# A change to a kernel

A Trainium2 kernel in raw Bass. Each change is traced through the code before it is run; then its result is given, and at the end why.

## The inputs

From the reference program:

~~~python
D_MODEL = 1024
BATCH = 1
SEQ = 256
DEPTH = 4
DEC_BATCH = 8
DEC_SEQ = 4
PAST_LEN = 256
PAGE_SIZE = 128
N_MIXERS = 3
N_A = (DEPTH + 2) // 3
N_B = (DEPTH + 1) // 3
N_C = DEPTH // 3
D_FF = 2816
NORM_EPS = 1e-6
RWKV_HEAD_DIM = 64
RWKV_HEADS = D_MODEL // RWKV_HEAD_DIM
RWKV_DECAY_LORA = 64
RWKV_AAA_LORA = 64
RWKV_MV_LORA = 32
RWKV_GATE_LORA = 160
RWKV_LNX_EPS = 64e-5
DIFF_HEADS = 8
DIFF_HEAD_DIM = 64
DIFF_E = 2 * DIFF_HEAD_DIM
DIFF_WIDTH = DIFF_HEADS * DIFF_E
SUBLN_EPS = 1e-5
Q_BLOCK = 128
REL_BUCKETS = 32
REL_MAX_EXACT = 16
REL_MAX_DIST = 128
GDN_HEADS = 8
GDN_DK = 128
GDN_DV = 128
GDN_CONV = 4
GDN_CHUNK = 64
GDN_QKV = GDN_HEADS * (2 * GDN_DK + GDN_DV)
GDN_IN = GDN_QKV + GDN_HEADS * GDN_DV + 2 * GDN_HEADS
kernel_name = 'hybrid_rwkv7_diffattn_gdn_macaron_step'
~~~

The reference program's inputs, by name, type and shape:

~~~text
x_prompt: float32 [1, 256, 1024]
x_sample: float32 [8, 4, 1024]
state_rwkv_wkv: float32 [2, 8, 16, 64, 64]
state_rwkv_shift: float32 [2, 8, 1024]
cache_attn_k: float32 [1, 20, 128, 8, 128]
cache_attn_v: float32 [1, 20, 128, 8, 128]
state_gdn: float32 [1, 8, 8, 128, 128]
state_gdn_conv: float32 [1, 8, 3, 3072]
page_table: int32 [8, 2]
norm_w: float32 [4, 3, 1024]
final_norm_w: float32 [1024]
ffn_w_gate: float32 [4, 2, 1024, 2816]
ffn_w_up: float32 [4, 2, 1024, 2816]
ffn_w_down: float32 [4, 2, 2816, 1024]
rwkv_mu: float32 [2, 6, 1024]
rwkv_w_rkv: float32 [2, 3, 1024, 1024]
rwkv_w_o: float32 [2, 1024, 1024]
rwkv_w0: float32 [2, 1024]
rwkv_w1: float32 [2, 1024, 64]
rwkv_w2: float32 [2, 64, 1024]
rwkv_a0: float32 [2, 1024]
rwkv_a1: float32 [2, 1024, 64]
rwkv_a2: float32 [2, 64, 1024]
rwkv_g1: float32 [2, 1024, 160]
rwkv_g2: float32 [2, 160, 1024]
rwkv_k_k: float32 [2, 1024]
rwkv_k_a: float32 [2, 1024]
rwkv_r_k: float32 [2, 16, 64]
rwkv_lnx_w: float32 [2, 1024]
rwkv_lnx_b: float32 [2, 1024]
rwkv_v0: float32 [1, 1024]
rwkv_v1: float32 [1, 1024, 32]
rwkv_v2: float32 [1, 32, 1024]
attn_w_qkv: float32 [1, 1024, 3072]
attn_w_o: float32 [1, 1024, 1024]
attn_lambda: float32 [1, 4, 64]
attn_subln_w: float32 [1, 128]
rel_bias: float32 [32, 8]
gdn_w_in: float32 [1, 1024, 4112]
gdn_conv_w: float32 [1, 4, 3072]
gdn_a_log: float32 [1, 8]
gdn_dt_bias: float32 [1, 8]
gdn_norm_w: float32 [1, 128]
gdn_w_o: float32 [1, 1024, 1024]
~~~

## The kernel

This version passes the check below. Parts that the changes do not touch are left out, as marked.

~~~python
import math
import numpy as np
import concourse.bass as bass
from concourse import mybir
from contextlib import ExitStack
D = 1024
SEQ = 256
DEC_B, DEC_T = 8, 4
NS = DEC_B * DEC_T
NT = SEQ + NS
CH = D // 128
DFF = 2816
# ... lines 13 to 15 left out
SLOTS = 4
# ... lines 17 to 21 left out
TOK_TILES = [(0, 128), (128, 128), (256, NS)]
RH = 16
DE = 64
RC = 64
NCHUNK = SEQ // RC
LADDER = 6
GH = 8
GROUP = 4
LEVELS = 7
def constant_table():
    m = np.arange(128)[:, None]
    n = np.arange(128)[None, :]
    parts, at = {}, 0
    cols = []
    def put(name, a):
        nonlocal at
        a = np.asarray(a, np.float32)
        full = np.zeros((128, a.shape[1]), np.float32)
        full[:a.shape[0]] = a
        cols.append(full)
        parts[name] = (at, at + a.shape[1])
        at += a.shape[1]
# ... lines 44 to 46 left out
    m64, n64 = m % RC, np.arange(RC)[None, :]
# ... lines 48 to 50 left out
    for i in range(1, LADDER):
        b = 2 ** i
        put(f"block{i}", (m64 // b == n64 // b + 1) & (m64 // b % 2 == 1))
    put("strict4", ((n > m) & (m // DEC_T == n // DEC_T))[:NS, :NS])
    put("incl4", ((n >= m) & (m // DEC_T == n // DEC_T))[:NS, :NS])
# ... lines 56 to 61 stand in the diff
    put("reset", np.broadcast_to(reset, (128, NT)))
    put("strict128", n > m)
    put("incl128", n >= m)
    put("after128", n < m)
# ... lines 66 to 84 left out
def attention_constants():
    parts, cols, at = {}, [], 0
    def put(name, a):
        nonlocal at
        full = np.zeros((128, a.shape[1]), np.float32)
        full[:a.shape[0]] = a
        cols.append(full)
        parts[name] = (at, at + a.shape[1])
        at += a.shape[1]
# ... lines 94 to 105 left out
    for r in range(4):
        own = (2 * r + row // 64)[:, None] == (np.arange(NS) // DEC_T)[None, :]
# ... lines 108 to 113 left out
def program(nc, t, stages):
# ... lines 115 to 119 left out
    with ctx:
        def sb(name, shape, dt=f32):
            return ctx.enter_context(nc.sbuf_tensor(name, shape, dt))
        def sem(name):
            return ctx.enter_context(nc.semaphore(name))
        x = sb("x", [128, CH, NT])
        h = sb("h", [128, CH, NT])
        ring = sb("ring", [128, SLOTS, 4096])
        work_at = nc.sbuf_base
        work = sb("work", [128, 12, CH, NT])
# ... lines 130 to 145 left out
        def const(name, p=128, n=None):
            a, b = CONST_COLS[name]
            return consts[0:p, a:b if n is None else a + n]
        ident = const("ident")
# ... lines 150 to 152 left out
        bank = [ctx.enter_context(nc.psum_tensor(f"bank{i}", [128, 512], f32)) for i in range(8)]
# ... lines 154 to 161 left out
        half_done = sem("half_done")
# ... lines 163 to 179 left out
        def vec(ap2d, n):
            at = len(rows)
# ... lines 182 to 206 left out
        def lora_units(j):
            kq = "(k q) n -> q k n"
            first = [(0, 128, 8, 64, t["rwkv_w1"][j].rearrange(kq, q=128)),
# ... lines 210 to 246 left out
        def W(i):
            return work[:, i]
        def by_feature(at):
            return prm[:, at:at + CH].unsqueeze(2).broadcast_to([128, CH, NT])
        R_, K_, V_, SW_, XX_, GATE_, BONUS_, XM0_, XM1_, A_, SV_, LORA_ = range(12)
# ... lines 252 to 304 stand in the diff
        shift_transposed = sem("shift_transposed")
        last_cols_ready = sem("last_cols_ready")
# ... lines 307 to 309 left out
        v_stored = sem("v_stored")
# ... lines 311 to 317 left out
        kk_ssq = sem("kk_ssq")
        kk_rms = sem("kk_rms")
# ... lines 320 to 330 stand in the diff
        x_ready = sem("x_ready")
        y_raw = sem("y_raw")
        y_ready = sem("y_ready")
        xy_raw = sem("xy_raw")
        rhs_raw = sem("rhs_raw")
        rhs_ready = sem("rhs_ready")
# ... lines 337 to 350 stand in the diff
        mean_raw = sem("mean_raw")
        centered = sem("centered")
# ... lines 353 to 359 left out
        state_out_ready_dve = sem("state_out_ready_dve")
        prompt_state_stored = sem("prompt_state_stored")
        chunk_tok_raw = sem("chunk_tok_raw")
        chunk_tok_ready = sem("chunk_tok_ready")
        chunk_a_raw = sem("chunk_a_raw")
# ... lines 365 to 368 left out
        so_raw = sem("so_raw")
        st_new_raw = sem("st_new_raw")
# ... lines 371 to 376 left out
            def after(s_, n=1):
                seen[s_] = seen.get(s_, 0) + n
                eng.wait_ge(s_, seen[s_])
# ... lines 380 to 456 left out
        sdiff_ready = ue_ready
        so2_raw = sem("so2_raw")
# ... lines 459 to 464 stand in the diff
        chunk_u_ready = pageT_ready_act
# ... lines 466 to 553 left out
        at = 0
# ... lines 555 to 610 left out
        def _(pe):
# ... lines 612 to 660 left out
            def rwkv(s, j):
# ... lines 662 to 717 left out
                for c in range(CH):
                    after(kk_squared)
                    nc.tensor.matmul(bank[c][:, 0:NT], blk64, W(LORA_)[:, c, :], start=True, stop=True).then_inc(kk_ssq, 1)
                for c in range(CH):
                    after(rk_ready)
                    after(kk_rms)
                    nc.tensor.matmul(bank[c][:, 0:NT], blk64, W(BONUS_)[:, c, :], start=True, stop=True).then_inc(rk_sum, 1)
                after(mixed_ready)
                for c in range(NCHUNK):
                    chunk_matrices(c)
                    if c:
# ... lines 729 to 738 stand in the diff
                for c in range(CH):
# ... lines 740 to 766 stand in the diff
                    nc.tensor.matmul(bank[c][:, 0:NT], blk64, W(PI_)[:, c, :], start=True, stop=True).then_inc(var_raw, 1)
                after(sd_ready, 8)
                after(og_ready, 8)
                square(b + 8, W(O_), 0, lambda d: None)
            def ladder(tn, levels, NL, Xm, XT, Ym, x_half=0, between=lambda k: None):
                after(xt_start)
                for e in range(2):
                    for q in range(2):
                        last = nc.tensor.transpose(bank[(4, 7)[e]][0:tn, 128 * q:128 * q + tn], XT[0:tn, 2 * e + q, 0:tn],
                                                   ident[0:tn, 0:tn])
                    last.then_inc(x0_raw, 1)
                between(0)
                for l in range(1, levels):
                    after(nl_ready)
                    for e in range(2):
                        after(x_ready)
                        for q in range(2):
                            i = 2 * e + q
                            last = nc.tensor.matmul(bank[(4, 7)[e]][0:tn, 128 * q:128 * q + tn], NL[0:tn, (l - 1) % NL.shape[1], i, 0:tn],
                                                    Xm[0:tn, i, 0:tn], start=True, stop=True)
                        last.then_inc(y_raw, 1)
                    for e in range(2):
                        after(y_ready)
                        for q in range(2):
                            i = 2 * e + q
                            if l < levels - 1:
                                c = 256 * x_half + 128 * q
                                nc.tensor.matmul(bank[5 + e][0:tn, c:c + tn], XT[0:tn, i, 0:tn], Ym[0:tn, i, 0:tn],
                                                 start=True, stop=True)
                            c = 256 * (1 - x_half) + 128 * q
                            last = nc.tensor.matmul(bank[5 + e][0:tn, c:c + tn], Ym[0:tn, i, 0:tn],
                                                    XT[0:tn, i, 0:tn], start=True, stop=True)
                        last.then_inc(xy_raw, 1)
                    between(l)
                after(x_ready, 2)
# ... lines 802 to 885 left out
            def chunk_output(c, g):
# ... lines 887 to 890 left out
                for q in range(4):
                    hp = 4 * g + q
                    for i in range(3):
                        for r in HALVES:
                            nc.tensor.matmul(bank[OS_BANK[g]][r, 64 * q:64 * q + 64],
                                             (T64, RU, v)[i][r, hp, :],
                                             (W(RT_)[r, hp, t], a[r, hp, 0, 0:64], a[r, hp, 1, 0:64])[i],
                                             start=(i == 0), stop=(i == 2), skip_group_check=True)
                    for i in range(2):
                        for r in HALVES:
# ... lines 901 to 951 stand in the diff
                pe.wait_ge(h_ready, 8 * (s + 1))
# ... lines 953 to 963 left out
                for i, (t0, tn) in enumerate(TOK_TILES):
                    for w, (src, raw, ready) in enumerate(((1, ktok_raw, ktok_ready), (2, vtok_raw, vtok_ready))):
# ... lines 966 to 970 left out
                        last.then_inc(raw, 1)
# ... lines 972 to 1182 left out
            for s, (kind, n) in enumerate(stages):
# ... lines 1184 to 1194 left out
                if kind == "ffn":
# ... lines 1196 to 1199 left out
                    with pe.Fori(0, 2) as i:
                        for j in range(4):
                            half = j % 2
# ... lines 1203 to 1223 left out
        def _(act):
# ... lines 1225 to 1233 left out
            def high_part(u, e):
                raw, k = weight_piece(u, e)
# ... lines 1236 to 1238 left out
            def rwkv(s, j):
# ... lines 1240 to 1274 left out
                nc.scalar.activation(W(AT_), W(XX_), ACT.Exp).then_inc(p_prev_ready, 1)
                for c in range(NCHUNK):
                    for a in range(3):
                        after(chunk_tok_raw)
                        nc.scalar.copy(tok[c % 2][a][:, :, :].rearrange("p c n -> p (c n)"), bank[TOK_BANK[a]][:, :]).then_inc(chunk_tok_ready, 1)
# ... lines 1280 to 1282 left out
                    for l in range(LADDER - 1):
                        for g in range(2):
                            after(inv_raw)
                            nc.scalar.copy(both[:, 4 * g:4 * g + 4].rearrange("p c w n -> p (c w n)"), bank[X_BANK[g]][:, :]).then_inc(inv_ready, 1)
# ... lines 1287 to 1289 left out
                    for g in range(2):
                        after(inv_raw)
                        nc.scalar.copy(XTfin[:, 4 * g:4 * g + 4, :],
# ... lines 1293 to 1311 stand in the diff
                for c in range(CH):
# ... lines 1313 to 1318 stand in the diff
                    for e in range(2):
                        after(y_raw)
                        nc.scalar.copy(Ym[0:tn, 2 * e:2 * e + 2, 0:tn], pairs((4, 7)[e])[0:tn, 0, :, 0:tn]).then_inc(y_ready, 1)
                    between(l)
            def chunk_rhs(g):
                after(chunk_r_raw)
                nc.scalar.copy(RU[:, 4 * g:4 * g + 4, :].rearrange("p c n -> p (c n)"), bank[RU_BANK[g]][:, 0:256]).then_inc(chunk_r_ready, 1)
# ... lines 1326 to 1348 stand in the diff
                    for d in range(8):
                        act.wait_ge(half_done, HD(b + 2 * i + d // 4, d % 4 // 2 + 1))
                        nc.scalar.activation(W(dst)[:, d, :], bank[d][:, 0:NT], ACT.Copy,
# ... lines 1352 to 1355 left out
                nc.scalar.copy(fbias, bank[0][0:AH, 0:FN]).then_inc(fb_ready, 1)
                after(sbias_raw)
                nc.scalar.copy(sbias[:, :], bank[1][:, 0:SK]).then_inc(sbias_ready, 1)
# ... lines 1359 to 1524 left out
        def _(dve):
# ... lines 1526 to 1549 left out
            def link(ins):
                steps[0] += 1
                ins.then_inc(dve_step, 1)
                dve.wait_ge(dve_step, steps[0])
            V = nc.vector
            TT = nc.vector.tensor_tensor
            def rwkv(s, j):
# ... lines 1557 to 1623 left out
                TT(W(BT_), W(BT_), W(PI_), ALU.mult).then_inc(mixed_ready, 1)
                for c in range(NCHUNK):
                    for k in range(4):
                        after(chunk_a_raw)
                        TT(amat[c % 2][:, 2 * k:2 * k + 2].rearrange("p c k n -> p (c k) n"),
                           bank[A_BANK[k]][:, :].rearrange("p (m n) -> p m n", n=128),
                           causal64.unsqueeze(1).broadcast_to([128, 4, 128]), ALU.mult).then_inc(chunk_a_ready, 1)
                        if k % 2:
                            dve.wait_ge(chunk_a_ready, 4 * NCHUNK * j + 4 * c + k + 1)
                            heads = slice(2 * k - 2, 2 * k + 2)
                            link(TT(Yc[:, heads], amat[c % 2][:, heads, 0, 64:128], first64.unsqueeze(1).broadcast_to([128, 4, 64]), ALU.mult))
                            TT(Yc[:, heads], Yc[:, heads], ident64.unsqueeze(1).broadcast_to([128, 4, 64]), ALU.add).then_inc(inv_start, 1)
                    for l in range(1, LADDER):
                        for g in range(2):
                            after(invy_raw)
                            TT(Yc[:, 4 * g:4 * g + 4], bank[Y_BANK[g]][:, 0:256].rearrange("p (c n) -> p c n", n=64),
# ... lines 1640 to 1670 stand in the diff
                for c in range(CH):
                    after(sd_ready)
                    link(V.reciprocal(W(PI_)[:, c, :], W(PI_)[:, c, :]))
                    link(TT(W(O_)[:, c, :], W(O_)[:, c, :], W(PI_)[:, c, :], ALU.mult))
                    lw, lb = LNW + 8 * j + c, LNB + 8 * j + c
# ... lines 1676 to 1683 stand in the diff
                    dve.wait_ge(half_done, HD(unit + c // 4, c % 4 // 2 + 1))
                    TT(x[:, c, :], x[:, c, :], bank[c][:, 0:NT], ALU.add).then_inc(x_updated, 1)
            def ladder(tn, levels, nt, Xboth, t_at=1, between=lambda k: None):
                many = lambda a: a.unsqueeze(1).broadcast_to([tn, GROUP, tn])
                xt = Xboth[0:tn, t_at, :, 0:tn]
                link(TT(xt, nt, many(const("level0", tn, tn)), ALU.mult))
                TT(xt, xt, many(const("ident", tn, tn)), ALU.add).then_inc(xt_start, 1)
                for e in range(2):
                    after(x0_raw)
                    V.tensor_copy(Xboth[0:tn, 1 - t_at, 2 * e:2 * e + 2, 0:tn], pairs((4, 7)[e])[0:tn, 0, :, 0:tn]).then_inc(x_ready, 1)
                between(0)
                for l in range(1, levels):
                    w = slice(0, 2) if l < levels - 1 else slice(t_at, t_at + 1)
                    for e in range(2):
                        after(xy_raw)
                        both = Xboth[0:tn, w, 2 * e:2 * e + 2, 0:tn]
                        TT(both, both, pairs(5 + e)[0:tn, w, :, 0:tn], ALU.add).then_inc(x_ready, 1)
                    between(l)
            def chunk_output(c, g):
                heads = slice(4 * g, 4 * g + 4)
                after(chunk_os_raw)
# ... lines 1705 to 1730 stand in the diff
                link(TT(lamw[:, 0, :], lamw[:, 0, :], lamw[:, 1, :], ALU.mult))
# ... lines 1732 to 1997 left out
        def _(pool):
            pool.dma_start(consts[:, :], t["consts"]).then_inc(consts_in, 16)
            for i in range(3):
                t0, tn = TOK_TILES[i]
# ... lines 2002 to 2010 left out
            def rwkv_loads(s, j):
                pool.wait_ge(x_updated, 8 * (s + 1))
                pool.dma_start(shift_rows, t["state_rwkv_shift"][j]).then_inc(shift_in, 16)
                if j:
                    pool.wait_ge(v_stored, 16)
                    pool.dma_start(W(BONUS_), vfirst_dram).then_inc(vfirst_in, 16)
            def rwkv(s, j):
# ... lines 2018 to 2020 left out
                pool.dma_start(t["rwkv_shift_s"][j], shift_out[1:9, :]).then_inc(shift_out_stored, 16)
# ... lines 2022 to 2048 stand in the diff
                    if l > depth:
                        after(y_raw, 2)
                    nc.gpsimd.tensor_tensor(NL[0:tn, (l - 1) % depth, :, 0:tn], nt,
                                            const(f"level{l}", tn, tn).unsqueeze(1).broadcast_to([tn, GROUP, tn]), ALU.mult)\
                      .then_inc(nl_ready, 1)
                after(y_raw, 2 * min(levels - 1, depth))
            def attention_loads(s):
                pool.wait_ge(x_updated, 8 * (s + 1))
                pool.dma_start(acon, t["attn_consts"]).then_inc(attn_in, 16)
                pool.dma_start(lamw.rearrange("p a n -> p (a n)"),
                               t["attn_lambda"][0].rearrange("a n -> (a n)").unsqueeze(0).broadcast_to([128, 256])).then_inc(attn_in, 16)
                pool.dma_start(rel_ext[0:BUCKETS], t["rel_bias"]).then_inc(attn_in, 16)
                pool.dma_start(page_ids[:, :], t["page_table"].rearrange("b g -> (b g)").unsqueeze(0)).then_inc(page_ids_in, 16)
# ... lines 2062 to 2073 left out
            def attention(s):
# ... lines 2075 to 2081 left out
                for i, (t0, tn) in enumerate(TOK_TILES):
                    for w, (name, ready) in enumerate((("attn_k", ktok_ready), ("attn_v", vtok_ready))):
                        after(ready)
                        if i < 2:
                            dst = t[name + "_p"][0, 0, t0:t0 + tn].rearrange("t h e -> t (h e)")
                        else:
                            dst = t[name + "_s"][0].rearrange("b t h e -> (b t) (h e)")
# ... lines 2089 to 2099 left out
            def gdn(s):
                src = t["state_gdn"][0].rearrange("b h k v -> h k b v")
                dst = t["gdn_state_s"][0].rearrange("b h k v -> h k b v")
# ... lines 2103 to 2179 left out
~~~

## The check

Each version is built for the chip and then run in the instruction-level simulator with its race detector on. The run must end, and the outputs must be finite and agree with the reference within bounds. A version can fail by a data race, a semaphore race, a deadlock, NaN or inf, wrong values, a read of memory that it has not written, or a refusal by the build. The simulator fills memory that was never written with NaN and refuses most reads of bytes that still belong to an earlier tile.

## Change 1, to the kernel above

~~~diff
--- before.py
+++ after.py
@@ -56,6 +56,14 @@
     for i in range(LEVELS):
         b = 2 ** i
         put(f"level{i}", (n // b == m // b + 1) & (n // b % 2 == 1))
+    half, tm, tn = m64 // NS, m64 % NS, n64 % NS
+    own = (tm // DEC_T == tn // DEC_T) & (tn >= tm + (n64 >= NS))
+    put("causal4", own)
+    solve = (half == 1) & (n64 >= NS)
+    put("ident4", solve & (tm == tn))
+    put("first4", solve & (tn == tm + 1) & (tn % 2 == 1))
+    put("second4", solve & (tn // 2 == tm // 2 + 1) & (tn // 2 % 2 == 1))
+    put("row_seq", tm // DEC_T == np.arange(DEC_B)[None, :])
     reset = np.ones(NT)
     reset[0:SEQ:RC] = 0
     reset[SEQ::DEC_T] = 0
@@ -252,53 +260,44 @@
         AT_, BT_, KT_, RT_, O_, P_, PI_, KN_ = SW_, XX_, K_, R_, XM0_, XM0_, XM1_, SV_
         lora_h = W(LORA_)
         scr = wflat[:, 8 * CH * NT:12 * CH * NT]
-        tokV, tokB, tokK = (scr[:, 1024 * i:1024 * i + 1024] for i in range(3))
-        AB_flat = sb("intra_ab", [128, 512])[:, :]
-        AB = AB_flat.rearrange("p (h n) -> p h n", h=4)
         tok = [[scr[:, 1536 * i + 512 * a:1536 * i + 512 * a + 512].rearrange("p (c n) -> p c n", n=64) for a in range(3)]
                for i in range(2)]
         amat = [scr[:, 3072 + 2048 * i:5120 + 2048 * i].rearrange("p (c k n) -> p c k n", k=2, n=128) for i in range(2)]
         both = scr[:, 7168:8192].rearrange("p (c w n) -> p c w n", w=2, n=64)
         RU = scr[:, 8192:8704].rearrange("p (c n) -> p c n", n=64)
-        NL = scr[:, 6144:7680].rearrange("p (l h n) -> p l h n", l=3, h=4)
-        X3 = scr[:, 7680:9216].rearrange("p (w h n) -> p w h n", w=3, h=4)
         hflat = h[:, :, :].rearrange("p c n -> p (c n)")
-        Rhs = hflat[:, 0:256]
-        Um = hflat[:, 256:512]
-        Tbd = hflat[:, 512:1536].rearrange("p (c n) -> p c n", n=128)
         PL = hflat[:, 1536:1568].rearrange("p (c n) -> p c n", n=4)
         PLs = hflat[:, 1568:1632].rearrange("p (c n) -> p c n", n=8)
         Tst_flat = hflat[:, 1632:2144]
         Tst = Tst_flat.rearrange("p (c n) -> p c n", n=64)
-        Ttmp = hflat[:, 2144:2272]
         T64, XTfin, Yc = (hflat[:, 512 * i:512 * i + 512].rearrange("p (c n) -> p c n", n=64) for i in range(3))
-        Ym = Tst_flat.rearrange("p (h n) -> p h n", h=4)
-        Amf = scr[:, 3072:4800]
-        Ams = Amf[0:NS, 0:384].rearrange("p (h k n) -> p h k n", h=4, k=3)
-        UE = [(Amf[0:NS, 512:1024], Amf[0:NS, 1024:1536]), (AB_flat[0:NS], scr[0:NS, 6144:6656])]
-        ST = Amf[:, 1536:1600].rearrange("p (w n) -> p w n", w=2)
-        Yms = Amf[0:NS, 1600:1728].rearrange("p (h n) -> p h n", h=4)
-        S0 = scr[0:64, 4800:5824].rearrange("p (b n) -> p b n", n=128)
-        Sout = scr[0:64, 6656:7680].rearrange("p (b n) -> p b n", n=128)
+        seqT = [scr[:, i:i + 1024].rearrange("p (c b n) -> p c b n", b=2, n=64) for i in (0, 3072, 4096, 7168)]
+        seqT_dec = [scr[:, i:i + 1024].rearrange("p (c b n) -> p c b n", b=2, n=64) for i in (5120, 6144, 1536, 8192)]
+        def spare(i, at):
+            return work[:, i, :, at:at + 64]
+        seqA, solve0, solve1, seqV = (spare(BT_, 64 * i) for i in range(4))
+        seqKB, seqAST, seqR, seqW = (spare(AT_, 64 * i) for i in range(4))
+        seqUV = spare(RT_, 0)
+        rowsKB = scr[:, 8704:9216].rearrange("p (c n) -> p c n", n=64)
+        rowsV, rowsKB_dec = Tst, seqUV
+        seqBK = [XTfin, Yc, scr[:, 2560:3072].rearrange("p (c n) -> p c n", n=64)] + [spare(RT_, 64 * i) for i in range(1, 4)]
+        seqS = work[:, K_:V_ + 1, :, 0:256].rearrange("p a c n -> p (a c) n")
         lastc = wflat[:, 24 * NT - 100:24 * NT - 28].rearrange("p (c n) -> p c n", n=9)
         ffn_before = {s: sum(k == "ffn" for k, _ in stages[:s]) for s in range(len(stages) + 1)}
         shift_rows = W(SV_).rearrange("p c n -> p (c n)")[0:8, 0:D]
         shift_out = W(SV_).rearrange("p c n -> p (c n)")[0:9, D:2 * D]
         shift_cols = W(LORA_).rearrange("p c n -> p (c n)")[:, 5 * NT:5 * NT + 64].rearrange("p (c b) -> p c b", b=8)
         omka = hflat[:, 2272:2280]
-        bank4h = bank[4][:, :].rearrange("p (h n) -> p h n", n=128)
         def pairs(i):
             return bank[i][:, :].rearrange("p (w h n) -> p w h n", w=2, h=2)
         blk64 = const("blk64")
         reset = const("reset")
+        ident_heads = const("ident64").unsqueeze(1).broadcast_to([128, CH, 64])
         ident64, causal64, first64 = const("ident64"), const("causal64"), const("first64")
         TOK_BANK, A_BANK = (0, 2, 1), (3, 0, 2, 1)
         X_BANK, Y_BANK, RU_BANK, OS_BANK = (3, 1), (0, 2), (4, 5), (6, 7)
-        strict4, incl4 = const("strict4", NS), const("incl4", NS)
         seq4 = const("seq4", NS)
-        HEADS = (3, 0, 1, 2)
         HALVES = (slice(0, 64), slice(64, 128))
-        XT_AT = (0, 2)
         vfirst_dram = nc.dram_tensor("v_first", (128, CH, NT), f32, kind="Internal").ap()
         shift_in = sem("shift_in")
         vfirst_in = sem("vfirst_in")
@@ -320,11 +319,8 @@
         rk_ready = sem("rk_ready")
         rk_sum = sem("rk_sum")
         mixed_ready = sem("mixed_ready")
-        tok_transposed = sem("tok_transposed")
-        tok_ready_act = sem("tok_ready_act")
         tok_ready_dve = sem("tok_ready_dve")
         a_raw = sem("a_raw")
-        a_masked = sem("a_masked")
         xt_start = sem("xt_start")
         nl_ready = sem("nl_ready")
         x0_raw = sem("x0_raw")
@@ -337,14 +333,22 @@
         u_raw = sem("u_raw")
         u_ready = sem("u_ready")
         ot_raw = sem("ot_raw")
-        t_ready = sem("t_ready")
-        state_transposed = sem("state_transposed")
-        state_out_ready = sem("state_out_ready")
         state_stored = sem("state_stored")
         s0_in = sem("s0_in")
-        s0_transposed = sem("s0_transposed")
-        t0_zeroed = sem("t0_zeroed")
-        t0_ready = sem("t0_ready")
+        seq_a_raw = sem("seq_a_raw")
+        seq_a_ready = sem("seq_a_ready")
+        seq_v_raw = sem("seq_v_raw")
+        seq_v_ready = sem("seq_v_ready")
+        seq_rows_ready = sem("seq_rows_ready")
+        seq_kb_raw = sem("seq_kb_raw")
+        seq_kb_ready = sem("seq_kb_ready")
+        seq_t_raw = sem("seq_t_raw")
+        seq_t_ready_act = sem("seq_t_ready_act")
+        seq_t_ready_dve = sem("seq_t_ready_dve")
+        seq_t_decayed = sem("seq_t_decayed")
+        seq_bk_ready = sem("seq_bk_ready")
+        seq_new_raw = sem("seq_new_raw")
+        seq_new_ready = sem("seq_new_ready")
         st_raw = sem("st_raw")
         st_ready = sem("st_ready")
         ue_ready = sem("ue_ready")
@@ -459,6 +463,16 @@
         sub_squared = sem("sub_squared")
         sub_ssq = kk_ssq
         sub_rms = sem("sub_rms")
+        seq_st_raw = st_raw
+        seq_st_ready = st_ready
+        seq_rhs_raw = rhs_raw
+        seq_rhs_ready = rhs_ready
+        seq_w_raw = u_raw
+        seq_w_ready = u_ready
+        seq_u_raw = st_new_raw
+        seq_uv_ready = ue_ready
+        seq_o_raw = so_raw
+        seq_o_ready = sem("seq_o_ready")
         chunk_r_raw = sT_raw
         chunk_r_ready = probT_ready
         chunk_u_raw = ktok_raw
@@ -729,10 +743,15 @@
                         for g in range(2):
                             chunk_rhs(c - 1, g)
                     chunk_inverse(c)
+                after(seq_rows_ready)
+                sample_matrices()
                 for g in range(2):
                     chunk_rhs(NCHUNK - 1, g)
+                sample_rows(2, rowsV, seq_v_raw)
                 for g in range(2):
                     chunk_solve(g)
+                after(s0_in, 16 * 8)
+                sample_transposes(0)
                 for g in range(2):
                     chunk_output(NCHUNK - 1, g)
                 after(chunk_state_ready, 2)
@@ -740,27 +759,31 @@
                     for r in HALVES:
                         last = nc.tensor.matmul(bank[7][r, 64 * c:64 * c + 64], T64[r, c, :], ident64[r], start=True, stop=True)
                 last.then_inc(prompt_state_transposed, 1)
-                after(t0_zeroed)
-                t0, tn = TOK_TILES[2]
-                for a, (src, dst) in enumerate(((V_, tokV), (BT_, tokB), (KT_, tokK))):
-                    for c in range(CH):
-                        last = nc.tensor.transpose(bank[2 * a + c // 4][0:tn, 128 * (c % 4):128 * (c % 4) + 128],
-                                                   W(src)[:, c, t0:t0 + tn], ident)
-                    last.then_inc(tok_transposed, 1)
-                after(tok_ready_act, 2)
-                after(tok_ready_dve)
-                for g in range(4):
-                    for i in HEADS:
-                        hp, r0 = 2 * g + i // 2, 64 * (i % 2)
-                        for kd, (l, r) in enumerate(((BT_, AT_), (KT_, AT_), (BT_, RT_), (KT_, RT_))):
-                            last = nc.tensor.matmul(bank[i][0:tn, 128 * kd:128 * kd + tn],
-                                                    W(l)[r0:r0 + 64, hp, t0:t0 + tn],
-                                                    W(r)[r0:r0 + 64, hp, t0:t0 + tn], start=True, stop=True)
-                        last.then_inc(a_raw, 1)
-                    ladder(tn, 2, NL, X3[:, 1], X3[:, XT_AT[0]], Yms, 1)
-                    for e in range(2):
-                        sample_states(g, e)
-                for c in range(CH):
+                after(seq_rows_ready)
+                sample_rows(4, rowsKB_dec, seq_kb_raw)
+                after(seq_a_ready)
+                after(seq_v_ready)
+                sample_transposes(1)
+                for b in (2, 3):
+                    after(seq_t_ready_act)
+                    after(seq_t_ready_dve)
+                    sample_transposes(b)
+                after(seq_t_ready_act, 2)
+                after(seq_t_ready_dve, 2)
+                sample_solve()
+                after(seq_kb_ready)
+                after(state_out_ready_dve)
+                after(seq_t_decayed)
+                for p in range(2):
+                    sample_state(p)
+                after(seq_o_ready)
+                for c in range(4):
+                    nc.tensor.matmul(bank[c][:, 0:NT], blk64, W(O_)[:, c, :], start=True, stop=True).then_inc(mean_raw, 1)
+                for p in (2, 3):
+                    after(seq_new_ready, 2)
+                    sample_state(p)
+                for c in range(4, CH):
+                    after(seq_new_ready)
                     nc.tensor.matmul(bank[c][:, 0:NT], blk64, W(O_)[:, c, :], start=True, stop=True).then_inc(mean_raw, 1)
                 for c in range(CH):
                     after(o_squared)
@@ -901,51 +924,75 @@
                             last = nc.tensor.matmul(bank[OS_BANK[g]][r, 256 + 64 * q:256 + 64 * q + 64], (bt, kt)[i][r, hp, :],
                                                     (RU, v)[i][r, hp, :], start=(i == 0), stop=(i == 1), skip_group_check=True)
                 last.then_inc(chunk_os_raw, 1)
-            def sample_states(g, e):
-                hp = 2 * g + e
-                after(s0_in, 32)
-                for b in range(DEC_B):
-                    last = nc.tensor.transpose(bank[0][:, 64 * b:64 * b + 64], S0[:, b, :], ident[0:64, 0:64])
-                last.then_inc(s0_transposed, 1)
-                after(t0_ready)
-                for b in range(DEC_B):
-                    c0 = SEQ + DEC_T * b
-                    last = nc.tensor.matmul(bank[1][:, 8 * b:8 * b + 8], Tbd[:, b, :],
-                                            work[:, RT_:AT_ + 1:AT_ - RT_, hp, c0:c0 + DEC_T], start=True, stop=True)
-                last.then_inc(st_raw, 1)
-                after(st_ready)
-                nc.tensor.matmul(bank[2][0:NS, 0:128], ST[:, 1, :], ident, start=True, stop=False, skip_group_check=True)
+            def sample_matrices():
+                for hp in range(CH):
+                    for r in HALVES:
+                        last = nc.tensor.matmul(bank[0][r, 64 * hp:64 * hp + 64], rowsKB[r, hp, :],
+                                                work[r, RT_:AT_ + 1:AT_ - RT_, hp, SEQ:], start=True, stop=True)
+                last.then_inc(seq_a_raw, 1)
+            def sample_rows(at, rows_, signal):
+                for hp in range(CH):
+                    for r in HALVES:
+                        last = nc.tensor.matmul(bank[at][r, 64 * hp:64 * hp + 64], rows_[r, hp, :], ident64[r],
+                                                start=True, stop=True)
+                last.then_inc(signal, 1)
+            def sample_transposes(b):
+                for i in range(2):
+                    for q in range(4):
+                        hp = 4 * i + q
+                        last = nc.tensor.transpose(bank[(1, 3) [i] if b % 2 == 0 else (0, 2)[i]][:, 128 * q:128 * q + 128],
+                                                   seqS[:, 4 * b + hp // 2, 128 * (hp % 2):128 * (hp % 2) + 128], ident)
+                    last.then_inc(seq_t_raw, 1)
+            def sample_solve():
+                st = bank[6][:, :].rearrange("p (c w n) -> p c w n", w=2, n=NS)
+                for hp in range(CH):
+                    for b in range(DEC_B):
+                        for r in HALVES:
+                            c0 = DEC_T * b
+                            last = nc.tensor.matmul(st[r, hp, :, c0:c0 + DEC_T], seqT[b % 4][r, hp, b // 4, :],
+                                                    work[r, RT_:AT_ + 1:AT_ - RT_, hp, SEQ + c0:SEQ + c0 + DEC_T],
+                                                    start=True, stop=True)
+                last.then_inc(seq_st_raw, 1)
+                def over_heads(at, pairs_, signal, first=True, final=True):
+                    for hp in range(CH):
+                        for i, (lhsT, rhs) in enumerate(pairs_):
+                            for r in HALVES:
+                                last = nc.tensor.matmul(bank[at][r, 64 * hp:64 * hp + 64], lhsT[r, hp, :], rhs[r, hp, :],
+                                                        start=(first and i == 0 and hp == 0), stop=final, skip_group_check=True)
+                    last.then_inc(signal, 1)
+                after(seq_st_ready)
+                over_heads(5, ((seqAST, ident_heads), (seqA, seqV)), seq_rhs_raw, final=False)
+                after(seq_rhs_ready)
+                over_heads(1, ((solve0, seqR),), seq_w_raw)
+                after(seq_w_ready)
+                over_heads(5, ((solve1, seqW),), seq_rhs_raw, first=False)
+                after(seq_rhs_ready)
+                over_heads(3, ((solve0, seqR),), seq_u_raw)
+                after(seq_uv_ready)
+                for hp in range(CH):
+                    for r in HALVES:
+                        last = nc.tensor.matmul(bank[0][r, NS * hp:NS * hp + NS], seqUV[r, hp, :], seqA[r, hp, 0:NS], start=True, stop=True)
+                last.then_inc(seq_o_raw, 1)
+            def sample_state(p):
+                after(seq_bk_ready, 2)
+                at = 4 + 2 * (p % 2)
                 for q in range(2):
-                    i = 2 * e + q
-                    last = nc.tensor.matmul(bank[2][0:NS, 64 * q:64 * q + 64], Ams[:, i, 0, :],
-                                            tokV[0:NS, 128 * hp + 64 * q:128 * hp + 64 * q + 64], start=False, stop=True,
-                                            skip_group_check=True)
-                last.then_inc(rhs_raw, 1)
-                after(rhs_ready)
+                    for b in range(4):
+                        for i in range(2):
+                            for e in range(2):
+                                g = (e + i) % 2
+                                nc.tensor.matmul(bank[at + e][HALVES[g], 256 * q + 64 * b:256 * q + 64 * b + 64],
+                                                 seqT_dec[b][HALVES[e], 2 * p + q, g, :], ident64[HALVES[e]],
+                                                 start=(q == 0 and b == 0), stop=False, skip_group_check=True)
                 for q in range(2):
-                    last = nc.tensor.matmul(bank[2][0:NS, 128 + 64 * q:128 + 64 * q + 64], X3[0:NS, XT_AT[0], 2 * e + q, 0:NS],
-                                            Rhs[0:NS, 64 * q:64 * q + 64], start=True, stop=True)
-                last.then_inc(u_raw, 1)
-                after(u_ready)
-                for q in range(2):
-                    i = 2 * e + q
-                    out = bank[3][64 * q:64 * q + 64, 0:NS]
-                    nc.tensor.matmul(out, Um[0:NS, 64 * q:64 * q + 64], Ams[:, i, 1, :], start=True, stop=False)
-                    last = nc.tensor.matmul(out, tokV[0:NS, 128 * hp + 64 * q:128 * hp + 64 * q + 64], Ams[:, i, 2, :],
-                                            start=False, stop=True)
-                last.then_inc(so_raw, 1)
-                for q in range(2):
-                    after(ue_ready)
-                    out = bank[4][64 * q:64 * q + 64, :]
-                    c = slice(128 * hp + 64 * q, 128 * hp + 64 * q + 64)
-                    nc.tensor.matmul(out, tokB[0:NS, c], UE[q][0], start=True, stop=False)
-                    last = nc.tensor.matmul(out, tokK[0:NS, c], UE[q][1], start=False, stop=True)
-                    last.then_inc(st_new_raw, 1)
-                after(t_ready)
-                for b in range(DEC_B):
-                    last = nc.tensor.transpose(bank[5 + b // 4][0:64, 128 * (b % 4):128 * (b % 4) + 128], Tst[:, b, :], ident)
-                last.then_inc(state_transposed, 1)
-                after(state_out_ready, 2)
+                    hp = 2 * p + q
+                    for i in range(2):
+                        for e in range(2):
+                            g = (e + i) % 2
+                            last = nc.tensor.matmul(bank[at + e][HALVES[g], 256 * q:256 * q + 256], seqUV[HALVES[e], hp, :],
+                                                    seqBK[hp % 6][HALVES[e], 4 * g:4 * g + 4, :], start=False, stop=True,
+                                                    skip_group_check=True)
+                last.then_inc(seq_new_raw, 1)
             def attention(s):
                 b = unit_base[s]
                 base = proj_before[s]
@@ -1293,19 +1340,24 @@
                                        bank[X_BANK[g]][:, :].rearrange("p (c w n) -> p c w n", w=2, n=64)[:, :, 1]).then_inc(inv_ready, 1)
                 for g in range(2):
                     chunk_rhs(g)
+                after(seq_v_raw)
+                nc.scalar.copy(seqV, bank[2][:, :].rearrange("p (c n) -> p c n", n=64)).then_inc(seq_v_ready, 1)
                 for g in range(2):
                     chunk_solve(g)
-                tn = NS
-                for a, dst in ((0, tokV), (2, tokK)):
-                    after(tok_transposed, 1 if a == 0 else 2)
-                    for i in range(2):
-                        last = nc.scalar.copy(dst[0:tn, 512 * i:512 * i + 512], bank[2 * a + i][0:tn, :])
-                    last.then_inc(tok_ready_act, 1)
-                for g in range(4):
-                    ladder(tn, 2, Yms)
+                sample_transposed(0)
+                after(seq_kb_raw)
+                nc.scalar.copy(seqKB, bank[4][:, :].rearrange("p (c n) -> p c n", n=64)).then_inc(seq_kb_ready, 1)
+                for b in range(1, 4):
+                    sample_transposed(b)
+                for raw, dst, at, ready in ((seq_st_raw, seqAST, 6, seq_st_ready), (seq_rhs_raw, seqR, 5, seq_rhs_ready),
+                                            (seq_w_raw, seqW, 1, seq_w_ready), (seq_rhs_raw, seqR, 5, seq_rhs_ready)):
+                    after(raw)
+                    nc.scalar.copy(dst, bank[at][:, :].rearrange("p (c n) -> p c n", n=64)).then_inc(ready, 1)
+                for p in range(4):
+                    after(seq_new_raw)
+                    dst = seqS[:, p:16:4, :].rearrange("p b (q e k) -> p e b q k", q=2, e=2)
                     for e in range(2):
-                        sample_states(g, e)
-                after(state_stored, 32)
+                        nc.scalar.copy(dst[:, e], bank[4 + 2 * (p % 2) + e][:, :].rearrange("p (q b k) -> p b q k", q=2, b=4)).then_inc(seq_new_ready, 1)
                 for c in range(CH):
                     after(centered)
                     nc.scalar.activation(W(PI_)[:, c, :], W(O_)[:, c, :], ACT.Square).then_inc(o_squared, 1)
@@ -1313,6 +1365,8 @@
                     after(var_raw)
                     nc.scalar.activation(W(PI_)[:, c, :], bank[c][:, 0:NT], ACT.Sqrt, scale=1.0 / DE,
                                          bias=eps_col[:, 2:3]).then_inc(sd_ready, 1)
+                after(prompt_state_stored, 32)
+                after(state_stored, 16 * 8)
             def ladder(tn, levels, Ym, between=lambda k: None):
                 between(0)
                 for l in range(1, levels):
@@ -1326,23 +1380,10 @@
             def chunk_solve(g):
                 after(chunk_u_raw)
                 nc.scalar.copy(RU[:, 4 * g:4 * g + 4, :].rearrange("p c n -> p (c n)"), bank[RU_BANK[g]][:, 256:512]).then_inc(chunk_u_ready, 1)
-            def sample_states(g, e):
-                after(s0_transposed)
-                src = bank[0][:, :].rearrange("p (b n) -> p b n", n=64)
-                nc.scalar.copy(Tbd[0:64, :, 0:64], src[0:64])
-                nc.scalar.copy(Tbd[64:128, :, 64:128], src[64:128]).then_inc(t0_ready, 1)
-                after(st_raw)
-                nc.scalar.copy(ST[:, :, :].rearrange("p w (b t) -> p w b t", t=DEC_T),
-                               bank[1][:, 0:64].rearrange("p (b w t) -> p w b t", w=2, t=DEC_T)).then_inc(st_ready, 1)
-                after(rhs_raw)
-                nc.scalar.copy(Rhs[0:NS, 0:128], bank[2][0:NS, 0:128]).then_inc(rhs_ready, 1)
-                after(u_raw)
-                nc.scalar.copy(Um[0:NS, 0:128], bank[2][0:NS, 128:256]).then_inc(u_ready, 1)
-                after(state_transposed, 1)
-                if g or e:
-                    after(state_stored, 32)
-                for i in range(2):
-                    nc.scalar.copy(Sout[:, 4 * i:4 * i + 4, :], bank[5 + i][0:64, :].rearrange("p (b n) -> p b n", n=128)).then_inc(state_out_ready, 1)
+            def sample_transposed(b):
+                after(seq_t_raw)
+                nc.scalar.copy(seqT[b][:, 0:4].rearrange("p c b n -> p (c b n)"), bank[0 if b % 2 else 1][:, :]).then_inc(seq_t_ready_act, 1)
+                after(seq_t_raw)
             def attention(s):
                 b = unit_base[s]
                 for i, dst in enumerate((0, 1, 2)):
@@ -1640,31 +1681,28 @@
                                const(f"block{l}").unsqueeze(1).broadcast_to([128, 4, 64]), ALU.mult).then_inc(invy_ready, 1)
                         if c and l in (2, 3):
                             chunk_output(c - 1, l - 2)
+                after(seq_a_raw)
+                over = lambda name: const(name).unsqueeze(1).broadcast_to([128, CH, 64])
+                link(TT(seqA, bank[0][:, :].rearrange("p (c n) -> p c n", n=64), over("causal4"), ALU.mult))
+                link(TT(solve0, seqA, over("first4"), ALU.mult))
+                TT(solve0, solve0, over("ident4"), ALU.add)
+                TT(solve1, seqA, over("second4"), ALU.mult).then_inc(seq_a_ready, 1)
+                sample_transposed(0)
                 for g in range(2):
                     chunk_output(NCHUNK - 1, g)
                 after(prompt_state_transposed)
                 V.tensor_copy(Tst.rearrange("p c n -> p (c n)"), bank[7][:, :]).then_inc(state_out_ready_dve, 1)
-                link(V.memset(Tbd, 0.0))
-                V.memset(Ttmp, 0.0).then_inc(t0_zeroed, 1)
-                t0, tn = TOK_TILES[2]
-                after(tok_transposed, 2)
-                for i in range(2):
-                    last = V.tensor_copy(tokB[0:tn, 512 * i:512 * i + 512], bank[2 + i][0:tn, :])
-                last.then_inc(tok_ready_dve, 1)
-                after(tok_transposed)
-                for g in range(4):
-                    for i in HEADS:
-                        after(a_raw)
-                        src = bank[i][0:tn, :].rearrange("p (k n) -> p k n", k=4)
-                        TT(AB[0:tn, i, 0:tn], src[:, 0, 0:tn], strict4, ALU.mult)
-                        TT(Ams[:, i, 0, :], src[:, 1, 0:tn], strict4, ALU.mult)
-                        last = TT(Ams[:, i, 1:3, :], src[:, 2:4, 0:tn], incl4.unsqueeze(1).broadcast_to([tn, 2, tn]), ALU.mult)
-                    last.then_inc(a_masked, 1)
-                    after(a_masked)
-                    ladder(tn, 2, AB[0:tn, :, 0:tn], X3[:, 0:2], 0)
-                    for e in range(2):
-                        sample_states(j, g, e)
-                after(state_transposed)
+                for b in range(1, 4):
+                    sample_transposed(b)
+                dve.wait_ge(seq_t_ready_dve, 4 * (j + 1))
+                after(seq_t_ready_act, 4)
+                for b in range(4):
+                    last = TT(seqT_dec[b], seqT[b], PLs[:, :, b:DEC_B:4].unsqueeze(3).broadcast_to([128, CH, 2, 64]), ALU.mult)
+                last.then_inc(seq_t_decayed, 1)
+                after(seq_u_raw)
+                TT(seqUV, bank[3][:, :].rearrange("p (c n) -> p c n", n=64), seqV, ALU.add).then_inc(seq_uv_ready, 1)
+                after(seq_o_raw)
+                TT(W(O_)[:, :, SEQ:], bank[0][:, 0:NS * CH].rearrange("p (c n) -> p c n", n=NS), seqAST[:, :, 0:NS], ALU.add).then_inc(seq_o_ready, 1)
                 for c in range(CH):
                     after(mean_raw)
                     V.scalar_tensor_tensor(W(O_)[:, c, :], bank[c][:, 0:NT], -1.0 / DE, W(O_)[:, c, :], ALU.mult, ALU.add).then_inc(centered, 1)
@@ -1676,8 +1714,7 @@
                     link(V.tensor_scalar(W(O_)[:, c, :], W(O_)[:, c, :], prm[:, lw:lw + 1], prm[:, lb:lb + 1], ALU.mult, ALU.add))
                     link(TT(W(O_)[:, c, :], W(O_)[:, c, :], W(BONUS_)[:, c, :], ALU.add))
                     TT(W(O_)[:, c, :], W(O_)[:, c, :], W(GATE_)[:, c, :], ALU.mult).then_inc(og_ready, 1)
-                if not j:
-                    dve.wait_ge(v_stored, 16)
+                after(state_stored, 16 * 8)
                 add_to_x(b + 8)
             def add_to_x(unit):
                 for c in range(CH):
@@ -1705,26 +1742,9 @@
                 V.tensor_copy(W(O_)[:, heads, RC * c:RC * c + RC], bank[OS_BANK[g]][:, 0:256].rearrange("p (c n) -> p c n", n=64))
                 link(TT(T64[:, heads], T64[:, heads], bank[OS_BANK[g]][:, 256:512].rearrange("p (c n) -> p c n", n=64), ALU.add))
                 TT(T64[:, heads], T64[:, heads], PL[:, heads, c:c + 1].broadcast_to([128, 4, 64]), ALU.mult).then_inc(chunk_state_ready, 1)
-            def sample_states(jj, g, e):
-                hp = 2 * g + e
-                ue = lambda src: src.unsqueeze(1).broadcast_to([NS, DEC_B, 64])
-                own = seq4.unsqueeze(2).broadcast_to([NS, DEC_B, 64])
-                dve.wait_ge(u_ready, 8 * jj + hp + 1)
-                for q in range(2):
-                    u_apart, v_apart = (a.rearrange("p (b n) -> p b n", b=DEC_B) for a in UE[q])
-                    TT(u_apart, ue(Um[0:NS, 64 * q:64 * q + 64]), own, ALU.mult)
-                    TT(v_apart, ue(tokV[0:NS, 128 * hp + 64 * q:128 * hp + 64 * q + 64]), own, ALU.mult).then_inc(ue_ready, 1)
-                after(so_raw)
-                TT(W(O_)[:, hp, SEQ:], bank[3][:, 0:NS], ST[:, 0, :], ALU.add)
-                after(st_new_raw, 2)
-                if hp:
-                    after(state_transposed)
-                else:
-                    after(prompt_state_stored, 32)
-                src = bank[4][:, :].rearrange("p (b n) -> p b n", n=64)
-                TT(Tst[0:64], Tbd[0:64, :, 0:64], src[0:64], ALU.add)
-                link(TT(Tst[64:128], Tbd[64:128, :, 64:128], src[64:128], ALU.add))
-                TT(Tst, Tst, PLs[:, hp, :].unsqueeze(2).broadcast_to([128, DEC_B, 64]), ALU.mult).then_inc(t_ready, 1)
+            def sample_transposed(b):
+                after(seq_t_raw, 2)
+                V.tensor_copy(seqT[b][:, 4:8].rearrange("p c b n -> p (c b n)"), bank[2 if b % 2 else 3][:, :]).then_inc(seq_t_ready_dve, 1)
             def attention(s):
                 b = unit_base[s]
                 after(attn_in, 48)
@@ -2022,27 +2042,37 @@
                 if not j:
                     pool.wait_ge(proj_evac, base + 28 + 8)
                     pool.dma_start(vfirst_dram, W(V_)).then_inc(v_stored, 16)
-                s0_src = t["state_rwkv_wkv"][j].rearrange("b h v k -> v b h k")
-                s_dst = t["rwkv_wkv_s"][j].rearrange("b h v k -> v b h k")
-                def load_s0(hp):
-                    for e in range(2):
-                        pool.dma_start(S0[:, :, 64 * e:64 * e + 64], s0_src[:, :, 2 * hp + e, :]).then_inc(s0_in, 16)
+                pool.wait_ge(v_stored, 16)
+                pool.wait_ge(chunk_a_raw, 4 * NCHUNK * (j + 1))
+                for g in range(2):
+                    src = t["state_rwkv_wkv"][j, 4 * g:4 * g + 4].rearrange("b (q h) v k -> h v (b q) k", h=4)
+                    for i in range(4):
+                        pool.dma_start(seqS[HALVES[g], :, 64 * i:64 * i + 64], src[i]).then_inc(s0_in, 16)
+                nc.gpsimd.memset(rowsV[:, :, NS:64], 0.0)
+                nc.gpsimd.tensor_copy(rowsV[:, :, 0:NS], W(V_)[:, :, SEQ:])
+                for i, src in enumerate((K_, BT_)):
+                    last = nc.gpsimd.tensor_copy(rowsKB[:, :, NS * i:NS * i + NS], W(src)[:, :, SEQ:])
+                last.then_inc(seq_rows_ready, 1)
+                for i, src in enumerate((K_, BT_)):
+                    last = nc.gpsimd.tensor_tensor(rowsKB_dec[:, :, NS * i:NS * i + NS].rearrange("p c (b t) -> p c b t", t=DEC_T),
+                                                   W(src)[:, :, SEQ:].rearrange("p c (b t) -> p c b t", t=DEC_T),
+                                                   PLs.unsqueeze(3).broadcast_to([128, CH, DEC_B, DEC_T]), ALU.mult)
+                last.then_inc(seq_rows_ready, 1)
                 after(state_out_ready_dve)
                 dst = t["rwkv_wkv_p"][j, 0].rearrange("(c e) v k -> e v c k", e=2)
                 for e in range(2):
                     pool.dma_start(dst[e], Tst[64 * e:64 * e + 64, :, :]).then_inc(prompt_state_stored, 16)
-                for g in range(4):
-                    after(a_masked)
-                    nl_levels(NS, 2, AB[0:NS, :, 0:NS], NL)
-                    if g == 0:
-                        load_s0(0)
-                    for hp in (2 * g, 2 * g + 1):
-                        after(s0_transposed)
-                        if hp < CH - 1:
-                            load_s0(hp + 1)
-                        after(state_out_ready, 2)
-                        for e in range(2):
-                            pool.dma_start(s_dst[:, :, 2 * hp + e, :], Sout[:, :, 64 * e:64 * e + 64]).then_inc(state_stored, 16)
+                after(seq_kb_ready)
+                for hp in range(CH):
+                    if hp >= 6:
+                        pool.wait_ge(seq_new_raw, 4 * j + 1)
+                    nc.gpsimd.tensor_tensor(seqBK[hp % 6], seqKB[:, hp:hp + 1, :].broadcast_to([128, DEC_B, 64]),
+                                            const("row_seq").unsqueeze(2).broadcast_to([128, DEC_B, 64]), ALU.mult).then_inc(seq_bk_ready, 1)
+                after(seq_new_ready, CH)
+                for g in range(2):
+                    dst = t["rwkv_wkv_s"][j, 4 * g:4 * g + 4].rearrange("b (q h) v k -> h v (b q) k", h=4)
+                    for i in range(4):
+                        pool.dma_start(dst[i], seqS[HALVES[g], :, 64 * i:64 * i + 64]).then_inc(state_stored, 16)
             def nl_levels(tn, levels, nt, NL):
                 depth = NL.shape[1]
                 for l in range(1, levels):
~~~

### Trace

1. Hunks in order:
   - Constants `causal4`, `ident4`, `first4`, `second4`, `row_seq` are added.
   - Buffer names: AB, Amf, UE, Tbd and S0 go; `seqT`, `seqT_dec`, `spare`, `seqS`, `seqBK` arrive, laid over `scr`, `h` and work slots 0 to 4.
   - Semaphores: nine removed, fifteen new, ten aliases.
   - PE: `sample_matrices`, `sample_rows`, `sample_transposes`, `sample_solve`, `sample_state`, banks 0 to 7.
   - ACT: copies, and end waits on `prompt_state_stored` and `state_stored`.
   - DVE: masks, transposed copies, decay, and `state_stored` in place of `v_stored`.
   - Pool: state DMAs, row copies, `seqBK` products, stores.

2. Constants. `m64` is [128,1] and `n64` is [1,64], so four constants are [128,64] and `row_seq` is [128,8]: 264 columns, 1056 bytes. `intra_ab` returns 2048. Space does not grow on these lines.

3. Does the DMA into `seqS` destroy prompt K or V still in use? `seqS` is `work[:, K_:V_ + 1, :, 0:256]`. Pool waits `v_stored` 16 and `chunk_a_raw` 4*NCHUNK*(j+1) = 16, then 32, which is DVE's own total of four per chunk. `TOK_BANK` (0,2,1) and `A_BANK` (3,0,2,1) share three banks, so the last A products come behind the token transposes; the body of `chunk_matrices` is left out. The Trainium skill's TensorE page says matmuls start and complete in program order, so the last increment covers the earlier reads. Pool reads only columns `SEQ:`, disjoint from the DMA.

4. Overlays in `scr` (9216 columns).
   - `seqT` is at 0, 3072, 4096, 7168; `seqT_dec` at 5120, 6144, 1536, 8192; each 1024 long, disjoint, with `seqBK[2]` at 2560 to 3072.
   - Chunk 3 uses `tok[1]` (1536 to 3072) and `amat[1]` (5120 to 7168). DVE writes `seqT_dec` only after `chunk_output(3)` has answered `chunk_os_raw`.
   - `seqT[0]` sits on `tok[0]`, last read for chunk 2, and `seqT[3]` on `both`; PE has left both before the first transposes.
   - `seqT_dec[3]` covers RU and rowsKB, whose readers precede `chunk_os_raw`.

   No live overlap.

5. Overlays in work and h. `seqUV` and `rowsKB_dec` are RT columns 0:64, chunk 0's, finished before chunk 3's matrices. `seqBK[5]` is RT 192:256, which `chunk_output(3)` reads; Pool writes it after `seq_kb_ready`, hence after `sample_rows(4)`, which PE issues after `chunk_output(3)`. `seqW` at AT 192:256 is written far behind `chunk_rhs(3)`. `rowsV` is Tst: PE reads it before `prompt_state_transposed`, and DVE overwrites it after. Closed.

6. Transposes and counters. For b = 0, PE writes banks 1 and 3 and raises `seq_t_raw` to 1 and 2. ACT waits 1, copies bank 1, then waits 2; DVE waits 2 and copies bank 3. Transposes(1) use banks 0 and 2, behind `seq_a_ready` and `seq_v_ready`. b = 2 needs both ready counts at 1, b = 3 at 2, then two more gives 4. DVE's absolute wait 4*(j+1) agrees. Batch 4g+b lands in `seqT[b][:, hp, g]`, matching `seqT[b % 4][r, hp, b // 4, :]`.

7. Can the engines wait in a circle? PE: rhs(3), rows(2), solve, transposes(0), output(3), prompt transposes, rows(4), transposes(1). ACT: rhs, seqV, solve, transposed(0), seqKB, transposed(1). DVE: seqA, transposed(0), output(3), Tst, transposed(1). Pool: rows, Tst store, `seqBK`. Each wait names something issued earlier. `seqBK` hp 6 waits `seq_new_raw` 4j+1, from state(0), which needs only two of `seq_bk_ready`. No circle.

8. Arithmetic. rowsKB holds K then B; seqA has rows K|B and columns R|A. R is inclusive and A strict. seqAST transposed plus seqA^T seqV gives the right side; seqV rows 32 to 63 are zero. With D = I + A1, D r, then r + A2 D r, then D again is the exact inverse for four tokens. The solve masks zero rows 0 to 31, so bank 3 + seqV is V|u. Adding seqAST[:, :, 0:32] gives the output. `seqKB` was multiplied by PLs before transposing, so old state and updates decay alike.

9. Accumulation flags. In bank 5, `start` is set for hp 0, i 0 on each half; other columns find clear bits and overwrite. The second `over_heads(5)` with `first=False` adds after ACT's synchronised read. Does a start in `sample_state` erase a partner? At q = 0, b = 0 each (bank at+e, half g) gets one start, before its other writes. The PSUM page of the Trainium skill puts the clear at bank × written quadrants, so the other half survives. Row tile e has a bank to itself there; elsewhere the two row tiles write different quadrants.

10. Banks 4 to 7. State(0) uses 4 and 5, after the `seq_kb_ready` and `seq_rhs_ready` reads; state(1) uses 6 and 7, after `seq_st_ready` and `state_out_ready_dve`. State(2) waits `seq_new_ready` 2, state(3) waits 4. Mean matmuls c = 4..7 wait 5, 6, 7, 8, exactly ACT's reads of banks 4, 5, 6, 7. Means 0 to 3 follow `seq_o_ready`, with banks 0 to 3 all consumed.

11. Squares into `W(PI_)` lie over `seqT[0]` and `seqT_dec[2]`. Does an early mean let ACT overwrite them before state(3)? ACT takes all four `seq_new_raw` first, so no.

12. Removed waits. DVE lost `v_stored` and `prompt_state_stored`; Pool now passes `v_stored` before state work, and DVE waits `state_stored` 128, eight DMAs of 16. The prompt store reads Tst inside h, and only ACT waits `prompt_state_stored` 32, after the sd loop. The next writer of h is in left-out norm lines; ACT reaches the next stage only after this wait. Not shown as a fault.

13. Operands. GpSimd touches no PSUM; patterns have at most three free dims, as the ladder's do. Aliases such as `rhs_raw`→ACT, `so_raw`→DVE and `u_ready`→PE keep their former waiting engine. The total semaphore count (net six more) and uses in the gdn stage are left out.

14. No printed line yields a fault. The riskiest new access is the `seqS` DMA over prompt K and V, closed by `pool.wait_ge(chunk_a_raw, 4 * NCHUNK * (j + 1))` with `v_stored`. The residual doubt is the h overwrite against the prompt store. The forecast is a pass.

Verdict before the run: it passes the check (chance of passing: 75 in 100).

### Result

The version failed with a data race.

~~~text
RaceCondition: Single-core race (core 0)
READ(ring) without proper synchronization with prior op WRITE(ring) that updates slot3_full to 224, but this READ only waited on slot3_full >= 208. The prior op is SDMA packets on HWDGE queue of SP (qSPDynamicHW) engines 0,1,2,3,4,5,6,7,8,9,10,11,12,13,14,15 (#57 on engine 0).
Prior Instruction I-182 :  SP DMACopy wait:S[half_done]>=80 out=[dt.float32@ring_set+12288:[[16384, 128], [512, 4], [1, 512]]] in=[dt.float32@in_rwkv_w_o_set:[[1024, 128], [131072, 4], [1, 512]]] queue=qSPDynamicHW mode=Copy oob_is_err=True cce_op=AluOpType.bypass single_packet=False ant_dge_precooked=True  update:S[slot3_full]+=16
Current Instruction I-4481 :  PE Matmult wait:S[slot3_full]>=96 out=[dt.float32@bank0_set:[[512, 128], [1, 288]]] in=[dt.float32@work_set+16128:[[27648, 128], [1, 288]], dt.float32@ring_set+12288:[[16384, 128], [1, 128]]] start_tensor_calc=True stop_tensor_calc=False tile_size=(128, 128) tile_position=(0, 0) 
~~~

## Trying a fix

The message: PE's I-4481 reads `ring` at 12288 (slot 3) with its own wait of only 96; the strongest `slot3_full` wait credited to it is 208, while SP's load I-182 of `rwkv_w_o` raises it to 224. Its moving operand, `work` plus 16128 = 7*2304, is `W(O_)`, so it belongs to `square(b + 8, W(O_), ...)`. There `b` is likely the stage's unit base, as `b = unit_base[s]` in `attention`. The new PE line `for b in (2, 3):` rebinds it in the same function, leaving unit 11, hence a stale count. DVE's `for b in range(1, 4):` and `for b in range(4):` likewise spoil `add_to_x(b + 8)`. The loops need another name; that leaves later uses untouched. ACT's loop has no later use of `b`.

~~~diff
--- before.py
+++ after.py
@@ -765,8 +765,8 @@
                 after(seq_v_ready)
                 sample_transposes(1)
-                for b in (2, 3):
+                for seq_b in (2, 3):
                     after(seq_t_ready_act)
                     after(seq_t_ready_dve)
-                    sample_transposes(b)
+                    sample_transposes(seq_b)
                 after(seq_t_ready_act, 2)
                 after(seq_t_ready_dve, 2)
@@ -1693,10 +1693,10 @@
                 after(prompt_state_transposed)
                 V.tensor_copy(Tst.rearrange("p c n -> p (c n)"), bank[7][:, :]).then_inc(state_out_ready_dve, 1)
-                for b in range(1, 4):
-                    sample_transposed(b)
+                for seq_b in range(1, 4):
+                    sample_transposed(seq_b)
                 dve.wait_ge(seq_t_ready_dve, 4 * (j + 1))
                 after(seq_t_ready_act, 4)
-                for b in range(4):
-                    last = TT(seqT_dec[b], seqT[b], PLs[:, :, b:DEC_B:4].unsqueeze(3).broadcast_to([128, CH, 2, 64]), ALU.mult)
+                for seq_b in range(4):
+                    last = TT(seqT_dec[seq_b], seqT[seq_b], PLs[:, :, seq_b:DEC_B:4].unsqueeze(3).broadcast_to([128, CH, 2, 64]), ALU.mult)
                 last.then_inc(seq_t_decayed, 1)
                 after(seq_u_raw)
~~~

With `b` kept, PE's output projection again waits for the load of its own weights, and `add_to_x` waits for the matching `half_done`. The rename adds no instruction, count or byte. The run stopped at the first layer's projection, so later stages, the second rwkv layer and the numerical comparison remain untested; the prompt store out of `h`, now awaited by ACT alone, is the chief remaining doubt. A pass is likelier than not. Chance of passing: 83 in 100.

The patched version passed the check.

The pass confirms the renames on PE and DVE together; neither was run alone, and the patched version was not run on a chip. They cure the fault and take back no part of the change. What `b` held before the loops is set in a left-out line, so that it was the unit base remains likely only; the renames change only what later lines read as `b`, and the pass bears out that this was the fault. ACT's `for b in range(1, 4):` is the same slip, harmless on the printed lines, and could be renamed too.

## Why change 1 failed

In Python a `for` loop binds its variable in the function that holds it, and the name keeps its last value after the loop until it is bound again. Before the change, PE's `for b in range(DEC_B):` stood in a function of its own, `sample_states`, where the name was local, so the tail kept its `b`.

A chip would be harmed: the Trainium skill's DMA page says that only the full increment means the data has landed, so old or partial weights can be multiplied.

The trace in hindsight. The false sentence that bears on the failure is step 14's: "No printed line yields a fault." Steps 6 and 7 walked the new transposes for banks, counts, layout and issue order, and did not ask what the loop variable held after the loop. Step 12 weighed the waits in front of `add_to_x(b + 8)` without asking what `b` held. No step visited PE's tail, `square(b + 8, W(O_), 0, lambda d: None)`.

Both tails are printed and sit in the same function as the new loops, so the clash could be read from the code on any schedule.

Step 1 also miscounts: the diff adds nine aliases, not ten. The doubt in steps 12 and 14 about the prompt store in `h` was not the failure, and the patched version leaves those waits as they were.

To carry over. When a change binds a name in a function, by a loop or by an assignment, check whether the function already uses that name and which later lines still read the old value; a wait whose count is computed from it can end up waiting for too little.
